# A change to a kernel

A Trainium2 kernel in raw Bass. Each change is traced through the code before it is run; then its result is given, and at the end why.

## The inputs

From the reference program:

~~~python
D_MODEL = 1024
BATCH = 1
SEQ = 1024
DEPTH = 2
ROPE_THETA = 10000.0
NORM_EPS = 1e-6
Q_BLOCK = 128
DIFF_HEADS = 4
DIFF_HEAD_DIM = 64
DIFF_QK_WIDTH = DIFF_HEADS * 2 * DIFF_HEAD_DIM
DIFF_WIDTH = DIFF_HEADS * 2 * DIFF_HEAD_DIM
DIFF_SUBLN_EPS = 1e-5
MLA_HEADS = 4
MLA_NOPE_DIM = 64
MLA_ROPE_DIM = 32
MLA_V_DIM = 64
MLA_Q_RANK = 256
MLA_KV_RANK = 128
MLA_WIDTH = MLA_HEADS * MLA_V_DIM
RET_HEADS = 4
RET_QK_DIM = 64
RET_V_DIM = 64
RET_CHUNK = 128
RET_QK_WIDTH = RET_HEADS * RET_QK_DIM
RET_WIDTH = RET_HEADS * RET_V_DIM
RET_GN_EPS = 1e-6
MIX_WIDTH = DIFF_WIDTH + MLA_WIDTH + RET_WIDTH
IN_SIZES = (DIFF_QK_WIDTH, DIFF_QK_WIDTH, DIFF_WIDTH,
            MLA_Q_RANK, MLA_KV_RANK, MLA_ROPE_DIM,
            RET_QK_WIDTH, RET_QK_WIDTH, RET_WIDTH, RET_WIDTH)
IN_COLS = sum(IN_SIZES)
FFN_HIDDEN = -(-8 * D_MODEL // (3 * 256)) * 256
kernel_name = "hybrid_diff_mla_retention_block"
_drawn_inputs = setup_inputs
def setup_inputs(seed: int = 0) -> dict:
    key = jax.random.key(seed)
    ks = jax.random.split(key, 24)
    f32 = jnp.float32
    L = DEPTH
    def dense(k, shape, fan_in):
        return jax.random.normal(k, shape, f32) * (fan_in ** -0.5)
    def gain(k, shape):
        return 1.0 + 0.01 * jax.random.normal(k, shape, f32)
    x = jax.random.normal(ks[0], (BATCH, SEQ, D_MODEL), f32)
    positions = (jnp.arange(SEQ, dtype=jnp.int32)[None, :]
                 + jax.random.randint(ks[1], (BATCH, 1), 0, 1024, dtype=jnp.int32))
    return {
        "x": x,
        "positions": positions,
        "attn_norm": gain(ks[2], (L, D_MODEL)),
        "w_in": dense(ks[3], (L, D_MODEL, IN_COLS), D_MODEL),
        "diff_lam_q1": 0.1 * jax.random.normal(ks[4], (L, DIFF_HEAD_DIM), f32),
        "diff_lam_k1": 0.1 * jax.random.normal(ks[5], (L, DIFF_HEAD_DIM), f32),
        "diff_lam_q2": 0.1 * jax.random.normal(ks[6], (L, DIFF_HEAD_DIM), f32),
        "diff_lam_k2": 0.1 * jax.random.normal(ks[7], (L, DIFF_HEAD_DIM), f32),
        "diff_subln": gain(ks[8], (L, 2 * DIFF_HEAD_DIM)),
        "mla_q_norm": gain(ks[9], (L, MLA_Q_RANK)),
        "mla_w_uq": dense(ks[10], (L, MLA_Q_RANK, MLA_HEADS * (MLA_NOPE_DIM + MLA_ROPE_DIM)), MLA_Q_RANK),
        "mla_kv_norm": gain(ks[11], (L, MLA_KV_RANK)),
        "mla_w_ukv": dense(ks[12], (L, MLA_KV_RANK, MLA_HEADS * (MLA_NOPE_DIM + MLA_V_DIM)), MLA_KV_RANK),
        "ret_gn_w": gain(ks[13], (L, RET_WIDTH)),
        "ret_gn_b": 0.01 * jax.random.normal(ks[14], (L, RET_WIDTH), f32),
        "w_out": dense(ks[15], (L, MIX_WIDTH, D_MODEL), MIX_WIDTH),
        "ffn_norm": gain(ks[16], (L, D_MODEL)),
        "w_gate": dense(ks[17], (L, D_MODEL, FFN_HIDDEN), D_MODEL),
        "w_up": dense(ks[18], (L, D_MODEL, FFN_HIDDEN), D_MODEL),
        "w_down": dense(ks[19], (L, FFN_HIDDEN, D_MODEL), FFN_HIDDEN),
        "final_norm": gain(ks[20], (D_MODEL,)),
    }
def setup_inputs(seed=0):
    import zlib
    import numpy as np
    out = dict(_drawn_inputs(seed))
    spreads = {}
    factors = {'attn_norm': 3.706,
     'diff_subln': 7.842,
     'mla_q_norm': 8.0,
     'mla_kv_norm': 8.0,
     'ret_gn_w': 8.0,
     'ret_gn_b': 8.0,
     'ffn_norm': 6.233,
     'final_norm': 5.914}
    for name, (base, spread) in spreads.items():
        noise = np.random.default_rng([zlib.crc32(name.encode()), seed]).standard_normal(out[name].shape)
        drawn = base * np.exp(spread * noise) if base else spread * noise
        out[name] = jnp.asarray(drawn.astype(out[name].dtype))
    for name, factor in factors.items():
        out[name] = (out[name] * factor).astype(out[name].dtype)
    return out
~~~

## The kernel

This version passes the check below. Parts that the changes do not touch are left out, as marked.

~~~python
import math
from contextlib import ExitStack
import numpy as np
import concourse.bass as bass
from concourse import mybir
F32 = mybir.dt.float32
F32R = mybir.dt.float32r
I32 = mybir.dt.int32
ALU = mybir.AluOpType
ACT = mybir.ActivationFunctionType
AX_X = mybir.AxisListType.X
P = 128
DEPTH = 2
SEQ = 1024
D = 1024
T = SEQ // P
KD = D // P
DESC = range(T - 1, -1, -1)
DIFF_HEADS, DIFF_DIM = 4, 64
# ... lines 20 to 26 left out
PAIRS = HALF // P
KH = KD // 2
# ... lines 29 to 36 left out
NORM_EPS, SUBLN_EPS, GN_EPS = 1e-6, 1e-5, 1e-6
# ... lines 38 to 43 left out
ATT_UNITS = DIFF_HEADS * T + MLA_HEADS * T
# ... lines 45 to 47 left out
NORM2_RINGS = 2 * KD + 2
RING = 2 * KD + 4 * (T + PT_RINGS) + (T + 4 * (2 * T + PT_RINGS)) + 2 * T + 2 * KD + NORM2_RINGS
# ... lines 50 to 56 stand in the diff
    return u // 4 + 1
DIFF_STEPS = range(-T, DIFF_HEADS * T + 2)
def diff_rings():
    ring, after = 2 * KD, {}
# ... lines 61 to 67 stand in the diff
def mla_back_rings():
    ring, back = 2 * KD + DIFF_HEADS * (T + PT_RINGS) + 2 * T, {}
    for a in range(MLA_HEADS * T + 3):
# ... lines 71 to 75 left out
        if a + T < MLA_HEADS * T:
# ... lines 77 to 83 stand in the diff
    s_done=2 * DIFF_HEADS * T + MLA_HEADS * T, s_max=2 * DIFF_HEADS * T + MLA_HEADS * T,
    s_exp=2 * DIFF_HEADS * T + MLA_HEADS * T,
    inv_sum=ATT_UNITS, lam_ratio=DIFF_HEADS * T, p_ready=DIFF_HEADS * T, pv_done=ATT_UNITS, o_free=ATT_UNITS,
    o_sq=DIFF_HEADS * T, o_ms=3 * DIFF_HEADS * T, o_rr=DIFF_HEADS * T, o_out=ATT_UNITS,
# ... lines 88 to 103 left out
SUM_CREDIT, STEP_CREDIT, X_CREDIT = 1, 1, T
# ... lines 105 to 109 left out
DN_STEPS = 7 * PAIRS
# ... lines 111 to 139 left out
def hybrid_block_kernel(nc, x, positions, attn_norm, w_in, diff_lam_q1, diff_lam_k1, diff_lam_q2, diff_lam_k2,
# ... lines 141 to 147 left out
    x_dram = nc.dram_tensor("x_scratch", (SEQ, D), F32, kind="Internal").ap()
    base = 16512
    KB = 1024
    HT, WSLOT, XREG, EREG, MREG, CREG = 0, 64 * KB, 128 * KB, 160 * KB, 176 * KB, 200 * KB
# ... lines 152 to 169 left out
    X = sb("X", [P, T, D], F32, XREG)
# ... lines 171 to 224 left out
    rows, rows1 = sb("rows", [P, 4, D], F32, MREG), sb("rows1", [P, 4, D], F32, EREG)
    row_square = sb("row_square", [P, D], F32, MREG + 16 * KB)
# ... lines 227 to 296 left out
    attn_gain = small(KD)
# ... lines 298 to 303 left out
    row_ss = small(T)
    row_ms = small(T)
    row_rstd = small(T)
# ... lines 307 to 329 left out
    with ctx:
        ctx.enter_context(nc.allow_non_contiguous_dma(reason="columns of gains and positions, a few KB"))
        banks = ctx.enter_context(nc.psum_tensor("banks", [P, 8, 512], F32))
        S = {name: ctx.enter_context(nc.semaphore(name)) for name in PER}
# ... lines 334 to 337 left out
        Z_BANK, O_BANK = 4, 7
# ... lines 339 to 341 left out
        NORM_BANKS = (4, 5, 6, 7)
# ... lines 343 to 357 left out
        MIXED_BLOCKS = [(half, k) for half in range(2) for k in range(KD - 2)]
        RET_BASE = RING - NORM2_RINGS - 2 * KD - RET_UNITS
# ... lines 360 to 362 left out
        def first_products_at(u):
# ... lines 364 to 370 stand in the diff
            return 0 if chunk == CH_RET + 1 else chunk % 2
        block = ctx.enter_context(nc.Block())
        @block.sync
        def _(sp):
            sp.dma_start(consts[:], const_dram).then_inc(S["const_in"], 16)
            sp.dma_start(ident[:], const_dram[:, C_IDENT:C_IDENT + P]).then_inc(S["const_in"], 16)
# ... lines 377 to 385 stand in the diff
                def arrives(dst, src, name):
                    sp.dma_start(dst, src).then_inc(S[name], 16)
                arrives(attn_gain[:], attn_norm[L].rearrange("(k p) -> p k", p=P), "params_in")
                arrives(lam_const[:], const2[L], "params_in")
                for i, v in enumerate((diff_lam_q1, diff_lam_k1, diff_lam_q2, diff_lam_k2)):
                    arrives(lam_vec[:, i, :], v[L].partition_broadcast(P), "params_in")
# ... lines 392 to 401 left out
                    load_columns(CH_RET + p, w_ret[2], [COL_RET + i * RET_W + p * P for i in range(4)], P)
# ... lines 403 to 416 stand in the diff
                        load_diff(h + 2)
                    elif h + 2 == CH_MLA:
                        arrives(w_mla[2][:], w_in[L].rearrange("(k p) n -> p k n", p=P)[:, :, COL_MLA:COL_MLA + MLA_COLS],
                                "w_in0")
                    elif h + 2 == CH_UKV:
# ... lines 422 to 437 left out
                for h in range(MLA_HEADS):
                    for t in DESC:
# ... lines 440 to 444 left out
                        if h * T + T - 1 - t == 25:
# ... lines 446 to 448 left out
                            arrives(gn_w[:], ret_gn_w[L].partition_broadcast(P), "ret_in")
                            arrives(gn_b[:], ret_gn_b[L].partition_broadcast(P), "ret_in")
                sp.wait_ge(S["mix_out0"], L * PER["mix_out0"] + PER["mix_out0"])
                sp.wait_ge(S["mix_out1"], L * PER["mix_out1"] + PER["mix_out1"])
                arrives(mixed_rows[:, :, 0:MIX_RET], mixed_dram.rearrange("(t p) d -> p t d", p=P)[:, :, 0:MIX_RET], "mix_in")
# ... lines 454 to 460 stand in the diff
                    arrives(X[:, 4 * half:4 * half + 4, :], x_dram.rearrange("(t p) d -> p t d", p=P)[:, 4 * half:4 * half + 4, :],
# ... lines 462 to 480 left out
                sp.sem_inc(S["passed"], 1)
# ... lines 482 to 511 left out
                sp.sem_inc(S["passed"], 1)
# ... lines 513 to 524 left out
                for i in range(A_RING, DN_STEPS):
                    sp.wait_ge(S["d_step"], L * PER["d_step"] + (i - A_RING + 1 + STEP_CREDIT))
                    if i == PAIRS - 1:
                        sp.sem_inc(S["passed"], 1)
# ... lines 529 to 537 left out
            sp.wait_ge(S["gu"], DEPTH * PER["gu"])
            sp.wait_ge(S["a_out"], DEPTH * PER["a_out"])
            sp.dma_start(final_gain[:], final_norm.partition_broadcast(P)).then_inc(S["final_in"], 16)
            for i, t in enumerate(FINAL_ORDER):
# ... lines 542 to 545 left out
                sp.dma_start(out[0].rearrange("(t p) d -> t p d", p=P)[t], X[:, t, :]).then_inc(S[f"y_out{i % 4}"], 16)
# ... lines 547 to 549 left out
        def _(pe):
            pe.wait_ge(S["const_in"], 64)
            pe.wait_ge(S["ident_ok"], 2)
            pe.sem_inc(S["d_step"], STEP_CREDIT)
# ... lines 554 to 561 left out
            with pe.Fori(0, DEPTH) as L:
# ... lines 563 to 573 left out
                def transpose_rows(tiles, ready, count, blocks=range(KD), n=4, n_banks=4):
                    pe.wait_ge(S[ready], L * PER[ready] + count)
                    for k in blocks:
                        bank = take_ring(n_banks)
                        for j in range(n):
                            tr = pe.transpose(bank[:, tokens(j)], tiles[:, j, tokens(k)], ident[:])
                        tr.then_inc(S["tr_done"], 1)
                def project(u, t, chunk, w, n, parts=(0, 1)):
                    if 0 in parts:
                        pe.wait_ge(S["w_hi"], L * PER["w_hi"] + PARTS * (chunk + 1))
# ... lines 584 to 593 stand in the diff
                                 split((ht_hi[:, k, tokens(t)], ht_lo[:, k, tokens(t)]), (w[0][:, k, :], w[1][:, k, :]))]
# ... lines 595 to 597 left out
                def keep_clock(n, bank=Z_BANK):
                    for _ in range(n):
# ... lines 600 to 605 stand in the diff
                project_early(0)
                project_early(1)
                transpose_rows(rows1, "n_xn", 8, range(KH))
                project_early(2)
# ... lines 610 to 617 stand in the diff
                    elif Z_MLA <= u < Z_MLA + T:
                        project(u, tile_of(u), CH_MLA, w_mla, MLA_COLS, (part,))
                def diff_transpose(u):
                    pe.wait_ge(S["rope_sum"], L * PER["rope_sum"] + u + 1)
                    bank = take_ring()
                    for v in range(4):
                        tr = pe.transpose(bank[:, tokens(v)], qk_rot[u % 2][:, v].rearrange("p c d -> p (c d)"), ident[:])
                    tr.then_inc(S["tr_done"], 1)
                    assert qk_ring[u] == ring[0]
# ... lines 627 to 678 left out
                def mla_up(u):
# ... lines 680 to 684 left out
                    if u == 0:
                        pe.wait_ge(S["s_exp"], L * PER["s_exp"] + 2 * DIFF_HEADS * T)
# ... lines 687 to 690 left out
                    products(banks[:, 2 * (u % 2), 0:MLA_HEADS * MLA_QK], pairs)
# ... lines 692 to 697 stand in the diff
                        diff_scores(a)
# ... lines 699 to 941 left out
                def transpose_last_tile():
                    pe.wait_ge(S["n_xn"], L * PER["n_xn"] + 2 * T)
# ... lines 944 to 1009 left out
        def _(act):
# ... lines 1011 to 1013 left out
            act.activation(sin_m[:, :, 1, :], red[:, :, 32:48], ACT.Sin)
# ... lines 1015 to 1020 stand in the diff
# ... lines 1021 to 1027 left out
                def square_rows(norm, i, t, ready, n):
                    act.wait_ge(S[ready], L * PER[ready] + n)
                    if norm * T + i:
                        act.wait_ge(S["n_sq"], L * PER["n_sq"] + norm * T + i)
                    act.activation(row_square[:], X[:, t, :], ACT.Square, accum_out=row_ss[:, t:t + 1])\
                        .then_inc(S["n_sq"], 1)
                def high_rows(half, gain, blocks=range(KD), ring_banks=NORM_BANKS):
                    for k in blocks:
                        r = round_ring()
                        act.activation(ht_hi[:, k, tokens(4 * half, 4)], banks[:, ring_banks[r % len(ring_banks)], :], ACT.Copy,
                                       scale=gain[:, k:k + 1] if gain is not None else 1.0).then_inc(S["tr_hi"], 1)
                def weights(chunk, parts=range(PARTS)):
                    if chunk < CH_MLA:
                        w, n = w_diff[chunk % 2], 3 * (chunk // 2 + 1)
                    elif chunk == CH_MLA:
                        w, n = w_mla, 7
                    elif chunk == CH_UKV:
                        act.wait_ge(S["w_gain"], L * PER["w_gain"] + 1)
                        return round_weights(chunk, 16 * 10, [(w_uq[0][:], w_uq[2][:]), (w_ukv[0][:], w_ukv[2][:])], 2)
                    elif chunk < CH_OUT:
                        w, n = w_ret, (11, 15)[chunk % 2]
                    else:
                        w, n = w_o[chunk % 2], (16, 11)[chunk % 2]
# ... lines 1051 to 1065 stand in the diff
                    if Z_MLA <= u < Z_MLA + T:
                        act.wait_ge(S["z_done"], L * PER["z_done"] + u + 1)
                        act.activation(m_z[:, u - Z_MLA, :], banks[:, z_bank(u), 0:MLA_COLS], ACT.Copy).then_inc(S["z_free"], 1)
                    if 0 <= u < DIFF_UNITS:
                        act.wait_ge(S["z_done"], L * PER["z_done"] + u + 1)
# ... lines 1071 to 1076 stand in the diff
                    bank = banks[:, TR_BANKS[r % 2], :].rearrange("p (a m n) -> p a m n", a=2, m=2)
                    act.activation(dq_hi[:, :, tokens(t)], bank[:, 0], ACT.Copy, scale=DIFF_SCALE)
                    act.activation(dk[:, :, tokens(t)], bank[:, 1], ACT.Copy).then_inc(S["tr_hi"], 1)
                def exponentials(j, dst, a, m, t):
                    act.wait_ge(S["s_max"], L * PER["s_max"] + j + 1)
                    act.activation(dst, SCORE[j % 2][:, 0:(t + 1) * P], ACT.Exp, bias=neg_max[:, a % 2, m:m + 1],
                                   accum_out=exp_sum[:, a % 2, m:m + 1]).then_inc(S["s_exp"], 1)
                def high_probs(a, t, hi=pt_hi, behind=0):
                    for b in range(0, t + 1, 4):
                        r = round_ring()
                        n = min(4, t + 1 - b)
                        if a >= 1:
                            act.wait_ge(S["pv_done"], L * PER["pv_done"] + a - behind)
                        act.activation(hi[:, b:b + n, :], banks[:, TR_BANKS[r % 2], 0:n * P].rearrange("p (b n) -> p b n", n=P),
                                       ACT.Copy).then_inc(S["tr_hi"], 1)
                def diff_square(a):
# ... lines 1093 to 1097 left out
                    act.activation(square_out[:], d_sum[a % 2][:], ACT.Square, scale=inv_sum[:, a % 4, 0:1],
                                   accum_out=o_ss[:, a % 2:a % 2 + 1]).then_inc(S["o_sq"], 1)
# ... lines 1100 to 1105 left out
                def mla_squares(u):
# ... lines 1107 to 1109 left out
                    act.activation(m_square[:], m_z[:, u, 0:Q_RANK], ACT.Square, accum_out=m_ss[:, 0, u:u + 1]).then_inc(S["m_sq2"], 1)
                    act.wait_ge(S["m_sq2"], L * PER["m_sq2"] + u + 1)
                    act.activation(m_square[:, 0:KV_RANK], m_z[:, u, Q_RANK:Q_RANK + KV_RANK], ACT.Square,
                                   accum_out=m_ss[:, 1, u:u + 1]).then_inc(S["m_sq"], 1)
# ... lines 1114 to 1118 left out
                def mla_up(u):
                    t = tile_of(u)
                    act.wait_ge(S["u_done"], L * PER["u_done"] + u + 1)
                    if u == 5:
                        act.wait_ge(S["mix_out0"], L * PER["mix_out0"] + 16 * DIFF_HEADS * T // 2)
                        act.wait_ge(S["mix_out1"], L * PER["mix_out1"] + 16 * DIFF_HEADS * T // 2)
                    qb = banks[:, 2 * (u % 2), 0:MLA_HEADS * MLA_QK].rearrange("p (h d) -> p h d", h=MLA_HEADS)
                    kvb = banks[:, 2 * (u % 2) + 1, :].rearrange("p (h d) -> p h d", h=MLA_HEADS)
# ... lines 1127 to 1133 stand in the diff
                    if DIFF_UNITS - 1 <= a <= DIFF_UNITS:
# ... lines 1135 to 1146 stand in the diff
                        mla_up(0)
# ... lines 1148 to 1353 left out
                act.wait_ge(S["u_c"], L * PER["u_c"] + PER["u_c"])
# ... lines 1355 to 1368 stand in the diff
                if t:
                    act.wait_ge(S["f_sq"], t)
                act.activation(row_square[:, 0:512], X[:, t, 0:512], ACT.Square, accum_out=left_ss[:, t:t + 1]).then_inc(S["f_sq"], 1)
            for t in range(4):
                act.wait_ge(S["x_done"], DEPTH * PER["x_done"] + 4 + t + 1)
                act.wait_ge(S["f_sq"], 4 + t)
                act.activation(row_square[:, 0:512], X[:, t, 512:D], ACT.Square, accum_out=row_ss[:, t:t + 1]).then_inc(S["f_sq"], 1)
        @block.vector
        def _(dve):
            dve.sem_inc(S["x_done"], X_CREDIT)
            dve.sem_inc(S["db_sum"], SUM_CREDIT)
# ... lines 1380 to 1404 left out
            for t in range(4, T):
                dve.wait_ge(S["n_rstd"], 1)
                dve.tensor_scalar(rows[:, t - 4, :], X[:, t, :], row_rstd[:, t:t + 1], None, ALU.mult).then_inc(S["n_xn"], 1)
            with dve.Fori(0, DEPTH) as L:
# ... lines 1409 to 1414 left out
                def scale_rows(tiles, roots, halves=(rows, rows1)):
                    for t in tiles:
                        dve.wait_ge(S["n_rstd"], L * PER["n_rstd"] + roots)
                        dve.tensor_scalar(halves[t // 4][:, t % 4, :], X[:, t, :], row_rstd[:, t:t + 1], None, ALU.mult)\
                            .then_inc(S["n_xn"], 1)
                def low_rows(half, gain, blocks=range(KD), ring_banks=NORM_BANKS):
                    for k in blocks:
                        r = low_ring()
                        at_ = tokens(4 * half, 4)
                        bank = banks[:, ring_banks[r % len(ring_banks)], :]
                        hi = ht_hi[:, k, at_].bitcast(F32)
                        if gain is None:
                            lo = dve.tensor_tensor(ht_lo[:, k, at_], bank, hi, ALU.subtract)
                        else:
                            lo = dve.scalar_tensor_tensor(ht_lo[:, k, at_], bank, gain[:, k:k + 1], hi, ALU.mult, ALU.subtract)
# ... lines 1430 to 1442 stand in the diff
                dve.tensor_tensor(neg_lam[:], neg_lam[:], lam_const[:, 0:1], ALU.subtract)
# ... lines 1444 to 1450 left out
                def diff_rotate(u):
                    if not 0 <= u < DIFF_UNITS:
                        return
                    bank = banks[:, z_bank(u), :]
                    dve.wait_ge(S["v_hi"], L * PER["v_hi"] + u + 1)
                    if u >= 2:
                        dve.wait_ge(S["rope_sum"], L * PER["rope_sum"] + u - 1)
                    rotate(bank[:, 0:2 * P], rope_a[u % 2], rope_b[u % 2], tile_of(u)).then_inc(S["rope_ab"], 1)
# ... lines 1459 to 1464 stand in the diff
                    bank = banks[:, TR_BANKS[r % 2], :].rearrange("p (a m n) -> p a m n", a=2, m=2)
                    dve.scalar_tensor_tensor(dq_lo[:, :, tokens(t)], bank[:, 0], DIFF_SCALE, dq_hi[:, :, tokens(t)].bitcast(F32),
                                             ALU.mult, ALU.subtract)
                    low = dk[64:P, :, tokens(t)]
                    dve.tensor_tensor(low, bank[64:P, 1], low.bitcast(F32), ALU.subtract).then_inc(S["tr_free"], 1)
# ... lines 1470 to 1500 left out
                def take_output(dst, bank, width):
                    dve.tensor_reduce(dst, bank[:, 0:2 * width].rearrange("p (c d) -> p d c", c=2), AX_X, ALU.add).then_inc(S["o_free"], 1)
# ... lines 1503 to 1506 left out
                def mla_latents(half):
                    units = slice(4 * half, 4 * half + 4)
                    tiles = slice(4 - 4 * half, T - 4 * half)
# ... lines 1510 to 1516 left out
                    dve.tensor_tensor(mk_b[:, units], zr[:, :, ::-1, :], sin_m[:, tiles][:, ::-1], ALU.mult).then_inc(S["m_kab"], 1)
# ... lines 1518 to 1521 left out
                for a in DIFF_STEPS:
# ... lines 1523 to 1525 left out
                    if 0 <= a - 1 < DIFF_UNITS:
# ... lines 1527 to 1537 stand in the diff
                    if 0 <= a < DIFF_UNITS:
# ... lines 1539 to 1605 left out
                def ret_inner(n):
                    p = n // T
                    if n == 0:
                        dve.wait_ge(S["ret_in"], L * PER["ret_in"] + PER["ret_in"])
# ... lines 1610 to 1638 left out
                    dve.sem_inc(S["passed"], 1)
# ... lines 1640 to 1691 left out
                def gu_sums(m, g, has_before):
# ... lines 1693 to 1696 left out
                    done = L * PER["f_sum"] + g * 8 + 4 * m
# ... lines 1698 to 1802 left out
                def activation_sums(g):
                    after("a_1", g, 1, 1)
                    after("a_0", g, 1, 1)
                    done = L * PER["a_sum"] + g * 4
# ... lines 1807 to 1819 left out
                def sums_down(i):
# ... lines 1821 to 1823 left out
                    done = L * PER["db_sum"] + dn_sums(i) + SUM_CREDIT
                    if p == 6:
# ... lines 1826 to 1829 left out
                        dve.wait_ge(S["db_sum"], done - 1)
# ... lines 1831 to 1833 left out
                    elif p == 4:
                        dve.tensor_tensor(raw, wd(WD22, k), wd11[:, k, :], ALU.subtract).then_inc(S["db_sum"], 1)
                        dve.wait_ge(S["db_sum"], done - 1)
                        dve.tensor_tensor(raw, raw, wd(WD21, k), ALU.subtract).then_inc(S["db_sum"], 1)
                def take_down(p):
# ... lines 1839 to 1842 left out
                    for j in range(4):
                        left, right = slice(0, 512), slice(512, D)
                        if p == 6:
                            dve.wait_ge(S["d_s1"], L * PER["d_s1"] + 4)
                            dve.tensor_tensor(d_s2[:, j, :], d_s1[:, j, :], banks[:, 4 + j, :], ALU.add).then_inc(S["d_s2"], 1)
                        elif p == 2:
                            dve.tensor_tensor(X[:, j, left], X[:, j, left], banks[:, j, :], ALU.add).then_inc(S["d_x11"], 1)
                        elif p == 7:
                            dve.tensor_tensor(d_s1[:, j, :], d_s1[:, j, :], banks[:, 4 + j, :], ALU.add).then_inc(S["d_s3"], 1)
                        elif p == 5:
                            dve.wait_ge(S["d_x2"], L * PER["d_x2"] + 8)
                            dve.tensor_tensor(X[:, 4 + j, right], X[:, 4 + j, right], banks[:, j, :], ALU.add).then_inc(S["d_x22"], 1)
                        elif p == 4:
                            dve.wait_ge(S["d_x22"], L * PER["d_x22"] + 4)
                            dve.tensor_tensor(X[:, 4 + j, left], X[:, 4 + j, left], banks[:, 4 + j, :], ALU.subtract).then_inc(S["x_done"], 1)
                        elif p == 3:
                            dve.wait_ge(S["d_x12"], L * PER["d_x12"] + 4)
                            dve.wait_ge(S["d_x11"], L * PER["d_x11"] + 4)
                            dve.tensor_tensor(X[:, j, right], X[:, j, right], banks[:, j, :], ALU.add).then_inc(S["x_done"], 1)
# ... lines 1862 to 1872 left out
            for t in FINAL_DVE:
                if t >= 4:
                    dve.wait_ge(S["n_xn"], DEPTH * PER["n_xn"] + t - 3)
                    scaled = dve.tensor_tensor(X[:, t, :], rows[:, t - 4, :], final_gain[:], ALU.mult)
                else:
                    dve.wait_ge(S["f_rstd"], 1)
                    scaled = dve.scalar_tensor_tensor(X[:, t, :], X[:, t, :], row_rstd[:, t:t + 1], final_gain[:], ALU.mult, ALU.mult)
                scaled.then_inc(S["y_dve"], 1)
        @block.gpsimd
        def _(pool):
            pool.memset(minus_half, -0.5).then_inc(S["half_ok"], 1)
# ... lines 1884 to 1897 stand in the diff
                        pool.wait_ge(S["n_ms"], L * PER["n_ms"] + done + i + 1)
                        inverse_root(row_rstd[:, cols], row_ms[:, cols]).then_inc(S["n_rstd"], 1)
                def weights(chunk, parts=range(PARTS)):
                    if chunk == CH_UKV:
                        pool.wait_ge(S["w_hi"], L * PER["w_hi"] + PARTS * (chunk + 1))
                        pool.tensor_tensor(w_uq[1][:], w_uq[2][:], w_uq[0][:].bitcast(F32), ALU.subtract)
                        pool.tensor_tensor(w_ukv[1][:], w_ukv[2][:], w_ukv[0][:].bitcast(F32), ALU.subtract).then_inc(S["w_lo"], 1)
                        return
                    w = (w_diff[chunk % 2] if chunk < CH_MLA else w_mla if chunk == CH_MLA else
                         w_ret if chunk < CH_OUT else w_o[chunk % 2])
                    step = KD // PARTS
                    for i in parts:
                        pool.wait_ge(S["w_hi"], L * PER["w_hi"] + PARTS * chunk + i + 1)
                        k = slice(i * step, (i + 1) * step)
# ... lines 1912 to 1918 stand in the diff
                    pool.wait_ge(S["rope_ab"], L * PER["rope_ab"] + n + 1)
                    a, b = (x[:].rearrange("p v s d -> p v (s d)").unsqueeze(2).to_broadcast([P, 4, copies, 64]) for x in (a, b))
                    return pool.tensor_tensor(dst[:] if copies > 1 else dst[:].unsqueeze(2), a, b, ALU.add)
# ... lines 1922 to 1927 left out
                def diff_root(a):
# ... lines 1929 to 1932 left out
                    pool.sem_inc(S["passed"], 1)
                    pool.tensor_scalar(o_ms[:, b], o_ss[:, b], 1.0 / (2 * DIFF_DIM), SUBLN_EPS, ALU.mult, ALU.add).then_inc(S["o_ms"], 1)
                    pool.wait_ge(S["o_ms"], L * PER["o_ms"] + 3 * a + 1)
                    inverse_root(o_rs[:, b], o_ms[:, b]).then_inc(S["o_ms"], 1)
# ... lines 1937 to 1944 left out
                def mla_roots(half):
                    units = slice(4 * half, 4 * half + 4)
                    pool.wait_ge(S["m_sq"], L * PER["m_sq"] + 4 * half + 4)
                    pool.sem_inc(S["passed"], 1)
                    pool.tensor_scalar(m_msq[:, 0, units], m_ss[:, 0, units], 1.0 / Q_RANK, NORM_EPS, ALU.mult, ALU.add)
                    pool.tensor_scalar(m_msq[:, 1, units], m_ss[:, 1, units], 1.0 / KV_RANK, NORM_EPS, ALU.mult, ALU.add).then_inc(S["m_ms"], 1)
                    pool.wait_ge(S["m_ms"], L * PER["m_ms"] + half + 1)
                    inverse_root(m_rs[:, 0, units], m_msq[:, 0, units])
                    inverse_root(m_rs[:, 1, units], m_msq[:, 1, units]).then_inc(S["m_rstd"], 1)
                def mla_k_rotation(units, kab):
# ... lines 1955 to 1957 left out
                    pool.tensor_tensor(m_k[:, units, :, NOPE:], a, b, ALU.add).then_inc(S["m_krope"], 1)
                def mla_q_rotation(t):
                    u = T - 1 - t
                    pool.wait_ge(S["m_qab"], L * PER["m_qab"] + u + 1)
                    pool.tensor_tensor(m_q[:, t, :, NOPE:], mq_a[u % 2][:].rearrange("p h s d -> p h (s d)"),
                                       mq_b[u % 2][:].rearrange("p h s d -> p h (s d)"), ALU.add).then_inc(S["m_qrope"], 1)
                for a in DIFF_STEPS:
# ... lines 1965 to 1976 left out
                    elif a == (CH_UKV - 2) * T + 1:
                        pool.wait_ge(S["w_in1"], L * PER["w_in1"] + 16 * 10)
                        pool.sem_inc(S["passed"], 1)
# ... lines 1980 to 1987 left out
                pool.wait_ge(S["mix_out0"], L * PER["mix_out0"] + 16 * DIFF_HEADS * T // 2)
                pool.wait_ge(S["mix_out1"], L * PER["mix_out1"] + 16 * DIFF_HEADS * T // 2)
# ... lines 1990 to 2018 left out
                def ret_root(m):
# ... lines 2020 to 2023 left out
                    pool.sem_inc(S["passed"], 1)
                    pool.tensor_tensor(r_ms[:, b, :].rearrange("p (i j) -> p i j", i=2), mv[:, b, :, 1].rearrange("p (i j) -> p i j", i=2),
                                       xz[:, p, 2:4].unsqueeze(1).to_broadcast([P, 2, 2]), ALU.add).then_inc(S["r_ms"], 1)
                    pool.wait_ge(S["r_ms"], L * PER["r_ms"] + m + 1)
                    inverse_root(r_rs[:, b, :], r_ms[:, b, :]).then_inc(S["r_rstd"], 1)
                def ret_finish(m):
# ... lines 2030 to 2033 left out
                    if m == 0:
                        pool.wait_ge(S["ret_in"], L * PER["ret_in"] + PER["ret_in"])
                    pool.tensor_tensor(r_norm[b][:], r_norm[b][:], w, ALU.mult).then_inc(S["r_gw"], 1)
                    pool.wait_ge(S["r_gw"], L * PER["r_gw"] + m + 1)
                    pool.tensor_tensor(r_norm[b][:], r_norm[b][:], bias, ALU.add).then_inc(S["r_gb"], 1)
# ... lines 2039 to 2078 left out
                def add_down(p):
# ... lines 2080 to 2082 left out
                    for j in range(4):
                        pool.wait_ge(S[taken], L * PER[taken] + j + 1)
                        if p == 6:
                            pool.tensor_tensor(X[:, j, 512:D], X[:, j, 512:D], d_s2[:, j, :], ALU.add).then_inc(S["d_x12"], 1)
                        else:
                            for cols in (slice(0, 512), slice(512, D)):
# ... lines 2089 to 2099 stand in the diff
                pool.tensor_tensor(X[:, t, :], rows[:, t - 4, :], final_gain[:], ALU.mult).then_inc(S["y_pool"], 1)
# ... lines 2101 to 2103 left out
            pool.sem_inc(S["passed"], 1)
            pool.tensor_tensor(row_ms[:, 0:4], left_ss, row_ss[:, 0:4], ALU.add).then_inc(S["f_ms"], 1)
            pool.wait_ge(S["f_ms"], 1)
            pool.tensor_scalar(row_ms[:, 0:4], row_ms[:, 0:4], 1.0 / D, NORM_EPS, ALU.mult, ALU.add).then_inc(S["f_ms"], 1)
            pool.wait_ge(S["f_ms"], 2)
            inverse_root(row_rstd[:, 0:4], row_ms[:, 0:4]).then_inc(S["f_rstd"], 1)
# ... lines 2110 to 2133 left out
~~~

## The check

Each version is built for the chip and then run in the instruction-level simulator with its race detector on. The run must end, and the outputs must be finite and agree with the reference within bounds. A version can fail by a data race, a semaphore race, a deadlock, NaN or inf, wrong values, a read of memory that it has not written, or a refusal by the build. The simulator fills memory that was never written with NaN and refuses most reads of bytes that still belong to an earlier tile. The race detector takes semaphore waits and drains, with what follows from them, as order. Queue order serves between TensorE's matmuls and transposes, except in the row-tile case below; on another engine it does not order a compute instruction's write after an earlier compute instruction's read, whatever the distance. It also counts as data races, when nothing orders them, two engines on one PSUM bank and 32-partition quadrant, reads included; two matmuls from different row tiles of one tiling mode into one bank and quadrant; and two Pool instructions in which different Q7 cores both read or both write the same 16 partitions, the cores being counted from each operand's start partition. A wait on an engine's compute instruction covers its earlier compute instructions. Most reads of SBUF or PSUM bytes last written under another tensor's name are refused, padding included.

## Change 1, to the kernel above

~~~diff
--- before.py
+++ after.py
@@ -50,7 +50,11 @@
 PARTS = 4
 V_SLOTS = T + 2
 def diff_transposes(a):
-    return [u for u in (a + T - 1,) if 0 <= u < DIFF_HEADS * T]
+    behind = {-4: (2,), -3: (3,), -2: (4,), -1: (5, 6), 0: (7,)}
+    return [u for u in (behind.get(a, ()) if a <= 0 else (a + T - 1,)) if u < DIFF_HEADS * T]
+EARLY_UNITS = 4
+def early_transposes(a):
+    return (0, 1) if a == -4 else ()
 def mla_roped(u):
     return 1 if u < 2 else 2 if u < 6 else 3
 def mla_scaled(u):
@@ -61,7 +65,7 @@
     for a in DIFF_STEPS:
         if 0 <= a - 1 < DIFF_HEADS * T:
             ring += groups_of_four(T - 1 - (a - 1) % T)
-        for u in diff_transposes(a):
+        for u in (*early_transposes(a), *diff_transposes(a)):
             ring += 1
             after[u] = ring
     return after
@@ -77,7 +81,7 @@
             ring += 1
     return back
 PER = dict(
-    params_in=16 * 8, ret_in=16 * 3, x_saved=16, x_back0=16, x_back1=16, mix_in=16,
+    params_in=16 * 8, ret_in=16 * 3, x_saved0=16, x_saved1=16, x_back0=16, x_back1=16, mix_in=16,
     w_in0=16 * (3 + 3 + 1 + 4 + 4 + 1), w_in1=16 * (3 + 3 + 4 + 1), w_gain=1, w_hi=PARTS * CHUNKS, w_lo=CHUNKS,
     lam=5, n_sq=2 * T, n_ms=5, n_rstd=5, n_xn=2 * T, tr_done=RING, tr_hi=RING - NORM2_RINGS - MLA_HEADS * T, tr_free=RING - 1,
     z_done=Z_UNITS, z_free=Z_UNITS, rope_ab=6 * T, rope_sum=6 * T, v_hi=6 * T,
@@ -364,7 +368,6 @@
             return (u - 11,) if 0 <= u - 11 < KD - 2 else ()
         def mixed_blocks(u):
             return MIXED_BLOCKS[u - 5:u - 4] if u >= 5 else []
-        EARLY_UNITS = 6
         FINAL_POOL, FINAL_DVE = (4, 5, 7), (6, 0, 1, 2, 3)
         FINAL_ORDER = (4, 5, 6, 0, 1, 7, 2, 3)
         def slot(chunk):
@@ -377,9 +380,7 @@
             sp.dma_start(xz[:], const_dram[:, C_XZ:C_XZ + 8]).then_inc(S["const_in"], 16)
             sp.dma_start(cd[:], const_dram[:, C_CD:C_CD + 2]).then_inc(S["const_in"], 16)
             sp.dma_start(pos_int[:], positions.rearrange("b (t p) -> p (b t)", p=P)).then_inc(S["pos_in"], 16)
-            for half in (1, 0):
-                tiles = slice(4 * half, 4 * half + 4)
-                sp.dma_start(X[:, tiles, :], x[0].rearrange("(t p) d -> p t d", p=P)[:, tiles, :]).then_inc(S[f"x_in{half}"], 16)
+            sp.dma_start(X[:, 4:T, :], x[0].rearrange("(t p) d -> p t d", p=P)[:, 4:T, :]).then_inc(S["x_in1"], 16)
             const2 = const_dram[:, C_LAM:C_LAM + 2 * DEPTH].rearrange("p (l c) -> l p c", l=DEPTH)
             mixed = mixed_dram.rearrange("(t p) d -> t p d", p=P)
             with sp.Fori(0, DEPTH) as L:
@@ -403,14 +404,17 @@
                 def load_out(c):
                     arrives(w_o[c][2][:], w_out[L].rearrange("(k p) n -> p k n", p=P)[:, :, c * 512:(c + 1) * 512],
                             f"w_in{c}")
+                def save_rows(half):
+                    sp.wait_ge(S[f"x_in{half}"], 16)
+                    sp.wait_ge(S["x_done"], L * PER["x_done"] + (X_CREDIT, 4)[half])
+                    tiles = slice(4 * half, 4 * half + 4)
+                    arrives(x_dram.rearrange("(t p) d -> p t d", p=P)[:, tiles, :], X[:, tiles, :], f"x_saved{half}")
                 sp.wait_ge(S["db_sum"], L * PER["db_sum"] + SUM_CREDIT)
                 load_diff(0)
+                save_rows(1)
                 sp.wait_ge(S["d_step"], L * PER["d_step"] + STEP_CREDIT)
                 load_diff(1)
-                sp.wait_ge(S["x_in0"], 16)
-                sp.wait_ge(S["x_in1"], 16)
-                sp.wait_ge(S["x_done"], L * PER["x_done"] + X_CREDIT)
-                arrives(x_dram.rearrange("(t p) d -> p t d", p=P), X[:], "x_saved")
+                save_rows(0)
                 def next_chunk(h):
                     sp.wait_ge(S["z_done"], L * PER["z_done"] + T * (h + 1))
                     if h + 2 < DIFF_HEADS:
@@ -454,7 +458,8 @@
                 sp.wait_ge(S["r_mx"], L * PER["r_mx"] + T // 2 + 1)
                 sp.sem_inc(S["passed"], 1)
                 load_out(1)
-                sp.wait_ge(S["x_saved"], L * PER["x_saved"] + 16)
+                sp.wait_ge(S["x_saved1"], L * PER["x_saved1"] + 16)
+                sp.wait_ge(S["x_saved0"], L * PER["x_saved0"] + 16)
                 sp.sem_inc(S["passed"], 1)
                 for half in range(2):
                     sp.wait_ge(S["tr_done"], L * PER["tr_done"] + RING - NORM2_RINGS - 2 + 2 * half)
@@ -584,10 +589,8 @@
                         pe.wait_ge(S["w_lo"], L * PER["w_lo"] + chunk + 1)
                         if u > T:
                             pe.wait_ge(S["z_free"], L * PER["z_free"] + u)
-                        elif u >= EARLY_UNITS:
+                        elif u >= EARLY_UNITS + 2:
                             pe.wait_ge(S["z_free"], L * PER["z_free"] + u - 1)
-                        elif u == 0:
-                            pe.wait_ge(S["x_done"], L * PER["x_done"] + X_CREDIT)
                     bank = banks[:, z_bank(u), 0:n]
                     for part in parts:
                         pairs = [pair for k in range(part * KD // 2, (part + 1) * KD // 2) for pair in
@@ -600,6 +603,8 @@
                         pe.matmul(banks[:, bank, :].rearrange("p (b n) -> p b n", b=4), ident_r[:],
                                   ident_r[:].unsqueeze(1).to_broadcast([P, 4, P]), start=True, stop=True)
                 transpose_rows(rows, "n_xn", 4)
+                pe.wait_ge(S["x_done"], L * PER["x_done"] + X_CREDIT)
+                keep_clock(8, 1)
                 ring_empty()
                 def project_early(u):
                     project(u, tile_of(u), 0, w_diff[0], 3 * P)
@@ -610,8 +615,6 @@
                 transpose_rows(rows1, "n_xn", 8, range(KH, KD))
                 project_early(3)
                 ring_empty()
-                project_early(4)
-                project_early(5)
                 def diff_project(u, part):
                     if EARLY_UNITS <= u < DIFF_UNITS:
                         project(u, tile_of(u), u // T, w_diff[u // T % 2], 3 * P, (part,))
@@ -692,6 +695,8 @@
                     products(banks[:, 2 * (u % 2) + 1, :], split((hi[:, 2, :], lo[:, 2, :]), (w_ukv[0][:], w_ukv[1][:])))\
                         .then_inc(S["u_done"], 1)
                 for a in DIFF_STEPS:
+                    for u in early_transposes(a):
+                        diff_transpose(u)
                     if a % T == 1:
                         diff_project(a + T, 0)
                     if 0 <= a < DIFF_UNITS and a % T:
@@ -1015,6 +1020,12 @@
             act.activation(sin_m[:, :, 0, :], red[:, :, 32:48], ACT.Sin, scale=-1.0)
             act.activation(cos_d[:], cosarg[:, :, 0:32], ACT.Sin)
             act.activation(cos_m[:], cosarg[:, :, 32:48], ACT.Sin).then_inc(S["tab_act"], 1)
+            act.wait_ge(S["x_in1"], 16)
+            act.dma_start(X[:, 0:4, :], x[0].rearrange("(t p) d -> p t d", p=P)[:, 0:4, :]).then_inc(S["x_in0"], 16)
+            for i in range(4):
+                if i:
+                    act.wait_ge(S["n_sq"], i)
+                act.activation(row_square[:], X[:, 4 + i, :], ACT.Square, accum_out=row_ss[:, 4 + i:5 + i]).then_inc(S["n_sq"], 1)
             with act.Fori(0, DEPTH) as L:
                 ring = [0]
                 def round_ring():
@@ -1051,15 +1062,12 @@
                     step = KD // PARTS
                     round_weights(chunk, 16 * n, [(w[0][:, i * step:(i + 1) * step, :], w[2][:, i * step:(i + 1) * step, :])
                                                   for i in parts])
-                for half in (1, 0):
-                    act.wait_ge(S[f"x_in{half}"], 16)
-                    for i in range(4):
-                        n = 4 * (1 - half) + i
-                        square_rows(0, n, 4 * half + i, "x_done", n + 1)
-                    if half:
-                        weights(0)
-                        act.wait_ge(S["params_in"], L * PER["params_in"] + PER["params_in"])
-                    high_rows(half, attn_gain)
+                weights(0)
+                act.wait_ge(S["params_in"], L * PER["params_in"] + PER["params_in"])
+                high_rows(1, attn_gain)
+                act.wait_ge(S["x_in0"], 16)
+                for t in range(4):
+                    square_rows(0, 4 + t, t, "x_done", 4 + t + 1)
                 act.wait_ge(S["lam"], L * PER["lam"] + 2)
                 act.activation(lam_exp[:], lam_sum[:], ACT.Exp).then_inc(S["lam"], 1)
                 def diff_v(u):
@@ -1071,6 +1079,13 @@
                         if u >= V_SLOTS:
                             act.wait_ge(S["pv_done"], L * PER["pv_done"] + u - V_SLOTS + 1)
                         act.activation(dv[u % V_SLOTS][:, 0, :], banks[:, z_bank(u), 2 * P:3 * P], ACT.Copy).then_inc(S["v_hi"], 1)
+                act.wait_ge(S["x_saved1"], L * PER["x_saved1"] + 16)
+                diff_v(0)
+                diff_v(1)
+                high_rows(0, attn_gain, range(KH))
+                diff_v(2)
+                high_rows(0, attn_gain, range(KH, KD))
+                diff_v(3)
                 def diff_qk(u):
                     t = tile_of(u)
                     r = round_ring()
@@ -1127,7 +1142,7 @@
                     act.activation(m_v[:, t, :, 0, :], kvb[:, :, NOPE:], ACT.Copy).then_inc(S["m_vhi"], 1)
                     act.activation(m_q[:, t, :, 0:NOPE], qb[:, :, 0:NOPE], ACT.Copy)
                     act.activation(m_k[:, u, :, 0:NOPE], kvb[:, :, 0:NOPE], ACT.Copy).then_inc(S["m_nope"], 1)
-                act.wait_ge(S["x_saved"], L * PER["x_saved"] + 16)
+                act.wait_ge(S["x_saved0"], L * PER["x_saved0"] + 16)
                 for a in DIFF_STEPS:
                     if 0 <= a - 1 < DIFF_UNITS:
                         high_probs(a - 1, tile_of(a - 1))
@@ -1135,12 +1150,15 @@
                         mla_high(a - DIFF_UNITS + 1)
                     if a == DIFF_UNITS:
                         mla_squares(T - 1)
+                    for u in early_transposes(a):
+                        diff_qk(u)
                     if a % T:
                         diff_exponentials(a)
-                        diff_v(a + T)
+                        if a + T >= EARLY_UNITS:
+                            diff_v(a + T)
                     for u in diff_transposes(a):
                         diff_qk(u)
-                    if a % T == 0:
+                    if a % T == 0 and a + T >= EARLY_UNITS:
                         diff_v(a + T)
                     diff_square(a - 2)
                     if a == DIFF_UNITS:
@@ -1355,14 +1373,13 @@
                 act.activation(u2[1][:], u2[1][:], ACT.Silu).then_inc(S["u_g1"], 1)
                 for i in range(DN_EARLY, DN_STEPS):
                     down_high(i)
+                    if i >= DN_STEPS - 5 and i < DN_STEPS - 1:
+                        n = i - (DN_STEPS - 5)
+                        square_rows(2, n, 4 + n, "x_done", X_CREDIT + n + 1)
                     if i == PAIRS + B_RING - 1:
                         act.wait_ge(S["d_step"], L * PER["d_step"] + (PAIRS + STEP_CREDIT))
                         for j in range(4):
                             act.activation(d_s1[:, j, :], banks[:, j, :], ACT.Copy).then_inc(S["d_s1"], 1)
-            for i in range(4):
-                act.wait_ge(S["x_done"], DEPTH * PER["x_done"] + i + 1)
-                act.wait_ge(S["n_sq"], DEPTH * PER["n_sq"] + i)
-                act.activation(row_square[:], X[:, 4 + i, :], ACT.Square, accum_out=row_ss[:, 4 + i:5 + i]).then_inc(S["n_sq"], 1)
             act.wait_ge(S["n_sq"], DEPTH * PER["n_sq"] + 4)
             for t in range(4):
                 act.wait_ge(S["d_x11"], (DEPTH - 1) * PER["d_x11"] + t + 1)
@@ -1430,13 +1447,12 @@
                         lo.then_inc(S["tr_free"], 1)
                 dve.wait_ge(S["params_in"], L * PER["params_in"] + PER["params_in"])
                 low_rows(1, attn_gain)
-                scale_rows(range(4), 2, (rows1, rows))
-                low_rows(0, attn_gain)
                 for m in range(2):
                     if m:
                         dve.wait_ge(S["lam"], L * PER["lam"] + 1)
                     dve.tensor_tensor_reduce(lam_prod[:], lam_vec[:, 2 * m, :], lam_vec[:, 2 * m + 1, :], 1.0, 0.0, ALU.mult,
                                              ALU.add, lam_sum[:, m:m + 1]).then_inc(S["lam"], 1)
+                scale_rows(range(4), 2, (rows1, rows))
                 dve.wait_ge(S["lam"], L * PER["lam"] + 3)
                 dve.tensor_tensor(neg_lam[:], lam_exp[:, 1:2], lam_exp[:, 0:1], ALU.subtract).then_inc(S["lam"], 1)
                 dve.wait_ge(S["lam"], L * PER["lam"] + 4)
@@ -1459,6 +1475,12 @@
                     v = u % V_SLOTS
                     dve.tensor_tensor(dv[v][:, 1, :], bank[:, 2 * P:3 * P], dv[v][:, 0, :].bitcast(F32), ALU.subtract)\
                         .then_inc(S["z_free"], 1)
+                diff_rotate(0)
+                diff_rotate(1)
+                low_rows(0, attn_gain, range(KH))
+                diff_rotate(2)
+                low_rows(0, attn_gain, range(KH, KD))
+                diff_rotate(3)
                 def diff_low(u):
                     t = tile_of(u)
                     r = low_ring()
@@ -1527,11 +1549,13 @@
                         low_probs(tile_of(a - 1))
                     if DIFF_UNITS - 1 <= a <= DIFF_UNITS:
                         mla_low_latents(a - DIFF_UNITS + 1)
-                    if a % T:
+                    for u in early_transposes(a):
+                        diff_low(u)
+                    if a % T and a + T >= EARLY_UNITS:
                         diff_rotate(a + T)
                     for u in diff_transposes(a):
                         diff_low(u)
-                    if a % T == 0:
+                    if a % T == 0 and a + T >= EARLY_UNITS:
                         diff_rotate(a + T)
                     if a % T == 0:
                         diff_maxima(a)
@@ -1884,14 +1908,19 @@
             pool.wait_ge(S["half_ok"], 1)
             def inverse_root(out_, in_):
                 return pool.tensor_tensor(out_, in_, minus_half[:, 0:in_.shape[1]], ALU.pow)
+            pool.wait_ge(S["n_sq"], 4)
+            pool.sem_inc(S["passed"], 1)
+            pool.tensor_scalar(row_ms[:, 4:T], row_ss[:, 4:T], 1.0 / D, NORM_EPS, ALU.mult, ALU.add).then_inc(S["n_ms"], 1)
+            pool.wait_ge(S["n_ms"], 1)
+            inverse_root(row_rstd[:, 4:T], row_ms[:, 4:T]).then_inc(S["n_rstd"], 1)
             with pool.Fori(0, DEPTH) as L:
                 def inverse_roots(norm, groups, done):
-                    squared = norm * T + (4 if norm == 0 and done else 0)
+                    squared = norm * T or 4
                     for i, (start, end) in enumerate(groups):
                         cols = slice(start, end)
                         squared += end - start
                         if norm:
-                            pool.wait_ge(S["n_xn"], L * PER["n_xn"] + T)
+                            pool.wait_ge(S["n_xn"], L * PER["n_xn"] + norm * T)
                         pool.wait_ge(S["n_sq"], L * PER["n_sq"] + squared)
                         pool.sem_inc(S["passed"], 1)
                         pool.tensor_scalar(row_ms[:, cols], row_ss[:, cols], 1.0 / D, NORM_EPS, ALU.mult, ALU.add).then_inc(S["n_ms"], 1)
@@ -1912,7 +1941,6 @@
                         st = pool.tensor_tensor(w[1][:, k, :], w[2][:, k, :], w[0][:, k, :].bitcast(F32), ALU.subtract)
                         if i == PARTS - 1:
                             st.then_inc(S["w_lo"], 1)
-                inverse_roots(0, [(4, T)], 0)
                 weights(0)
                 inverse_roots(0, [(0, 4)], 1)
                 def rotation(n, a, b, dst, copies):
@@ -2089,11 +2117,7 @@
                                 pool.tensor_tensor(X[:, 4 + j, cols], X[:, 4 + j, cols], d_s1[:, j, :], ALU.add).then_inc(S["d_x2"], 1)
                 add_down(6)
                 add_down(7)
-            pool.wait_ge(S["n_sq"], DEPTH * PER["n_sq"] + 4)
-            pool.sem_inc(S["passed"], 1)
-            pool.tensor_scalar(row_ms[:, 4:T], row_ss[:, 4:T], 1.0 / D, NORM_EPS, ALU.mult, ALU.add).then_inc(S["n_ms"], 1)
-            pool.wait_ge(S["n_ms"], DEPTH * PER["n_ms"] + 1)
-            inverse_root(row_rstd[:, 4:T], row_ms[:, 4:T]).then_inc(S["n_rstd"], 1)
+                inverse_roots(2, [(4, T)], 5)
             pool.wait_ge(S["final_in"], 16)
             def final_scale(t):
                 pool.wait_ge(S["n_xn"], DEPTH * PER["n_xn"] + t - 3)
~~~

### Trace

1. Hunks in order.
- `diff_transposes`, `early_transposes`, `EARLY_UNITS` 6→4, `diff_rings`: places of transposes 0..7 in the TR ring.
- `PER`: `x_saved` becomes `x_saved0`, `x_saved1`.
- SP: only X tiles 4..7 are loaded here; `save_rows(half)` stores in halves; both are awaited before the reload.
- PE: `x_done` wait moved from `u == 0` to before `keep_clock(8, 1)` (bank 1); the z_free threshold stays at u≥6; units 4 and 5 leave the early part; early transposes are added.
- ACT: DMA of X tiles 0..3 (`x_in0`), pre-loop squares of tiles 4..7, squares for the next layer inside the down loop, `diff_v(0..3)` between `high_rows` halves, `diff_qk` for early units.
- DVE: lam products before `scale_rows`, `diff_rotate(0..3)` between `low_rows` halves, `diff_low` for early units.
- Pool: the root for columns 4..7 goes pre-loop and to the loop's end; the post-loop copy is removed.

2. Ring order. `DIFF_STEPS` starts at -8. New list: a=-4 gives 0,1 then 2; -3 gives 3; -2 gives 4; -1 gives 5,6; 0 gives 7; a=1 gives 8. Each unit appears once. `diff_rings` begins at 16: unit 0 →17, 1→18, 2→19, 7→24. PE has made 8+8 norm transposes, so `assert qk_ring[u] == ring[0]` meets 17 at unit 0. ACT and DVE take early, then normal units in the same order. RING is unchanged: still one per unit.

3. n_sq, PER 16. Pre-loop 4; L=0 norm 0 waits `4+t` and adds 4 →8; norm 1 adds 8 →16; the down squares wait 16+n and add 4 →20. L=1 norm 0 waits 16+4+t, met exactly. End: 36, which the final `DEPTH * PER + 4` asks for. No count is short.

4. n_ms and n_rstd, PER 5. Pool pre-loop makes 1; `inverse_roots(0, [(0, 4)], 1)` starts squared at `0 or 4` = 4, waits n_sq 8 and n_ms 2. Norm 1 supplies three more by PER, giving 5. Then `inverse_roots(2, [(4, T)], 5)` waits n_sq 20 and n_ms 6. For L=1 each is five (or sixteen) higher. The removed post-loop block asked for n_sq 36 and n_ms 11; iteration 1 asks for 16+20=36 and 5+6=11. DVE's pre-loop `n_rstd` 1 is now met by Pool's pre-loop block.

5. Is row_rstd[4:8] overwritten while DVE still scales norm 1? `pool.wait_ge(S["n_xn"], ... + norm * T)` is 16 at L=0. n_xn is 4 pre-loop, 8 after norm 0, 16 after norm 1, so all readers have finished. Columns 0..3 in L=1 are covered by the same earlier Pool wait.

6. x_done, credit 8, PER 8. In layer 0 p=4 makes 9..12 (tiles 4..7), p=3 makes 13..16 (tiles 0..3). Down squares wait 8+n+1 = 9..12: the right tile. L=1 norm 0 waits 8+4+t+1 = 13..16: right. `save_rows(1)` waits 12, `save_rows(0)` 16. At L=0 the credits pass at once, but `x_in1` and `x_in0` guard the data. The Pool parts of X are under `d_x2` and `d_x12`, awaited by DVE before x_done.

7. The new load of X tiles 0..3 on ACT: an ACT DMA is a legal HWDGE copy, increment 16. ACT waits `x_in0` before squares; DVE reads these tiles after n_rstd 2, which follows n_sq 8; SP waits `x_in0` itself. All readers are covered.

8. Could ACT stall the down phase? PAIRS is 1408/128 = 11, DN_STEPS 77, so squares follow down_high(72..75). `take_down(4)` needs products of steps up to 65, all rounded by then. DVE's place for it is in left-out lines, as is B_RING; if it follows the ACT pattern `PAIRS + B_RING - 1`, it comes at 66+B_RING-1, no later than 72 for B_RING≤7. Nothing printed closes a cycle; this remains a residual risk. row_square is written at MREG+16 KB about four steps sooner than before; the names sharing those bytes in the down phase are left out.

9. PE start. At L=1, is bank 1 still being read when `keep_clock(8, 1)` writes it? p=3 reads banks 0..3 and ends with x_done 16; PE waits exactly 8+8. The same wait guards project_early(0), replacing the one removed. In L=0 nothing reads bank 1. Operands of keep_clock are those already in use, and later projections on the bank are ordered by TensorE.

10. Interleaving. PE: 8 transposes, ring empty, projects 0,1, four transposes, project 2, four transposes, project 3, ring empty. ACT: high_rows(1), squares, lam, v0, v1, four high, v2, four high, v3. DVE: low_rows(1), lam products, scale, lam, rot0, rot1, four low, rot2, four low, rot3. DVE's lam 3 comes from ACT, which needs only lam 2 and x_in0. PE's second four wait for tr_free of the first four, released before rot2. rot2 needs rope_sum 1, rot3 rope_sum 2; those are Pool units 0 and 1, whose `qk_rot` buffers are the first two. If Pool has weight work between, ACT reaches its loop without rot2 or rot3. No cycle.

11. Data of projects 0..3: tiles 7..4, i.e. tokens 512 up, while `high_rows(0)` writes tokens below 512. Unit 4 uses tile 3; PE has passed `ring_empty()` for all 16, and each low piece follows its high piece.

12. Steps -4 to 0. Rotation u needs rope_sum u-1, and Pool's sum u must follow transpose u-2. At a=-4 PE transposes 0 and 1 (sums 1, 2 exist), DVE lows 0,1, rotates 4 (sum 3, freed by transpose 0), then low 2. a=-3: rotate 5 needs sum 4, freed by transpose 1. a=-1: rotate 7 needs sum 6, freed by transpose 3; transpose 6 needs sum 7, freed by transpose 4. a=0: transpose 7 needs sum 8, freed by 5. Each dependence points backward. The exact Pool placement is left out, but `qk_ring` follows the new map.

13. Z banks. Units 4,5 have no z_free wait, as before; their banks had to coexist with 0..3. Unit 6 waits z_free 5, given by rotate(4) at a=-4. At a=-8 the guards `a + T >= EARLY_UNITS` suppress unit 0 on ACT and DVE, so no second increment of v_hi or z_free occurs.

14. Storage reuse: does `diff_v(0)` hit X before it is saved? ACT waits x_saved1 first, while tiles 0..3 are unsaved and rows1 (EREG) is still to be transposed. The addresses of `dv`, `rope_a`, `qk_rot` are left out. If they lie in X tiles 4..7, the DVE and Pool writes are also covered: DVE through v_hi, Pool through rope_ab. If one lay in lower X or EREG, it would race. From the later x_saved0 wait before the loop, the split matches the former layout, but it is not proved.

15. Store and reload. The reload waits both x_saved semaphores; each has one 16-increment DMA per layer, so no partial sum of two transfers meets a wait. The Trainium skill's DMA page says only the full count means landed; that holds. Layer 1's save of half 1 follows x_done 12, behind the earlier reload.

16. Forecast. All printed counts and dependence chains close. The riskiest access is the early `dv`/rope writing, closed for upper X by `act.wait_ge(S["x_saved1"], ...)`; the next is row_square in the down loop. Should a fault exist, a data race on aliased bytes is likeliest. A pass is expected.

Verdict before the run: it passes the check (chance of passing: 77 in 100).

### Result

The version passed the check. It also gave the right result on a Trainium2 chip.

## Why change 1 passed

A near version failed with a semaphore race:

~~~text
SemaphoreRace: Activation (I-19305) waits for semaphore $102 x_saved >= 16, which can be met by SP (I-374) (incremented it to 16) and also by SP (I-399) (incremented it to 32): on hardware the wait may pass after either.
~~~

From that version to this one:

~~~diff
--- before.py
+++ after.py
@@ -82,5 +82,5 @@
     return back
 PER = dict(
-    params_in=16 * 8, ret_in=16 * 3, x_saved=32, x_back0=16, x_back1=16, mix_in=16,
+    params_in=16 * 8, ret_in=16 * 3, x_saved0=16, x_saved1=16, x_back0=16, x_back1=16, mix_in=16,
     w_in0=16 * (3 + 3 + 1 + 4 + 4 + 1), w_in1=16 * (3 + 3 + 4 + 1), w_gain=1, w_hi=PARTS * CHUNKS, w_lo=CHUNKS,
     lam=5, n_sq=2 * T, n_ms=5, n_rstd=5, n_xn=2 * T, tr_done=RING, tr_hi=RING - NORM2_RINGS - MLA_HEADS * T, tr_free=RING - 1,
@@ -409,5 +409,5 @@
                     sp.wait_ge(S["x_done"], L * PER["x_done"] + (X_CREDIT, 4)[half])
                     tiles = slice(4 * half, 4 * half + 4)
-                    arrives(x_dram.rearrange("(t p) d -> p t d", p=P)[:, tiles, :], X[:, tiles, :], "x_saved")
+                    arrives(x_dram.rearrange("(t p) d -> p t d", p=P)[:, tiles, :], X[:, tiles, :], f"x_saved{half}")
                 sp.wait_ge(S["db_sum"], L * PER["db_sum"] + SUM_CREDIT)
                 load_diff(0)
@@ -459,5 +459,6 @@
                 sp.sem_inc(S["passed"], 1)
                 load_out(1)
-                sp.wait_ge(S["x_saved"], L * PER["x_saved"] + 32)
+                sp.wait_ge(S["x_saved1"], L * PER["x_saved1"] + 16)
+                sp.wait_ge(S["x_saved0"], L * PER["x_saved0"] + 16)
                 sp.sem_inc(S["passed"], 1)
                 for half in range(2):
@@ -1079,5 +1080,5 @@
                             act.wait_ge(S["pv_done"], L * PER["pv_done"] + u - V_SLOTS + 1)
                         act.activation(dv[u % V_SLOTS][:, 0, :], banks[:, z_bank(u), 2 * P:3 * P], ACT.Copy).then_inc(S["v_hi"], 1)
-                act.wait_ge(S["x_saved"], L * PER["x_saved"] + 16)
+                act.wait_ge(S["x_saved1"], L * PER["x_saved1"] + 16)
                 diff_v(0)
                 diff_v(1)
@@ -1142,5 +1143,5 @@
                     act.activation(m_q[:, t, :, 0:NOPE], qb[:, :, 0:NOPE], ACT.Copy)
                     act.activation(m_k[:, u, :, 0:NOPE], kvb[:, :, 0:NOPE], ACT.Copy).then_inc(S["m_nope"], 1)
-                act.wait_ge(S["x_saved"], L * PER["x_saved"] + 32)
+                act.wait_ge(S["x_saved0"], L * PER["x_saved0"] + 16)
                 for a in DIFF_STEPS:
                     if 0 <= a - 1 < DIFF_UNITS:
~~~

The riskiest place is the first activation write that waits for only half of X to be saved. `act.wait_ge(S["x_saved1"], L * PER["x_saved1"] + 16)` stands before `diff_v(0)`, while the store from `save_rows(0)` may still be in flight. It holds because `arrives(..., f"x_saved{half}")` gives each store its own semaphore: per layer, one DMA raises `x_saved1` by 16, so the wait has one possible source.

The near version sent both stores to `"x_saved"` with `x_saved=32`, and ACT waited for `+ 16`. The message names this: I-19305 waits for `x_saved >= 16`, "which can be met by SP (I-374)" and "also by SP (I-399)". These are likely the stores of half 1 and half 0. SP does not wait for the first store's completion before issuing the second.

The deciding rule is in the message and in the Trainium skill's DMA page: two DMAs in flight on one semaphore can fill a count together, so 16 need not mean that the first has landed. The kernel before the change had one X store per layer on `x_saved`, so its wait for 16 asked for the whole increment. Which bytes an early `diff_v` would damage is left out, and harm on a chip is not run.

The trace in hindsight. The forecast was right. Step 15 decided it: one 16-increment DMA per layer on each semaphore. It applied this to the reload and did not name ACT's early wait, which step 14 relied on and step 16 quoted.

Step 10 is false in "which needs only lam 2 and x_in0": ACT's queue also passes `weights(0)`, `params_in`, `high_rows(1, attn_gain)` and the `square_rows` waits, with `x_done` at L*8 + 5 to 8. All come earlier, so its conclusion stands.

Step 14 rested on unprinted addresses, step 8 on unprinted DVE order and `B_RING`, steps 10 and 12 partly on unprinted Pool placement, and step 13 on `z_bank`. The pass settles those doubts for the simulator: no reported race on aliased bytes, no deadlock. The chip run gave the right result.

To carry over. When one DMA is split into two that can be in flight together, check that a wait for the first alone has a semaphore that the second does not increment; a partial count on a shared one does not show which has landed.
